# A change to a kernel

A Trainium2 kernel in raw Bass. Each change is traced through the code before it is run; then its result is given, and at the end why.

## The inputs

From the reference program:

~~~python
D_MODEL = 1024
BATCH = 1
SEQ = 512
DEPTH = 2
N_MIXERS = 2
N_A_LAYERS = (DEPTH + 1) // 2
N_B_LAYERS = DEPTH // 2
GDN_HEADS = 8
GDN_DK = 128
GDN_DV = 128
GDN_CONV = 4
GDN_CHUNK = 64
GDN_HK = GDN_HEADS * GDN_DK
GDN_HV = GDN_HEADS * GDN_DV
GDN_IN = 2 * GDN_HK + 2 * GDN_HV + 2 * GDN_HEADS
GDN_CONV_CH = 2 * GDN_HK + GDN_HV
DSW_GROUPS = ((128, 1), (512, 4), (2048, 16))
DSW_N_GROUPS = len(DSW_GROUPS)
DSW_HEADS = 8
DSW_DH = 64
DSW_HG = DSW_HEADS * DSW_DH
DSW_IN = 3 * DSW_N_GROUPS * DSW_HG
REL_BUCKETS = 32
REL_MAX_DIST = 2048
REL_HEADS = DSW_N_GROUPS * DSW_HEADS
FFN_HIDDEN = -(-8 * D_MODEL // (3 * 256)) * 256
RMS_EPS = 1e-6
HEAD_DIM = 64
ROPE_THETA = 10000.0
NORM_EPS = 1e-6
NEG = -1e30
BRANCH_W = D_MODEL // 2
N_BRANCH = 4
NSA_HEADS = BRANCH_W // HEAD_DIM
NSA_KV = 2
NSA_R = NSA_HEADS // NSA_KV
CMP_LEN = 32
CMP_STRIDE = 16
CMP_HIDDEN = 256
SEL_LEN = 64
SEL_TOPK = 16
NSA_WINDOW = 512
SEL_Q_CHUNK = 32
FORCE_BONUS = 1e3
SWA_KV = 2
Q_BLOCK = 128
def setup_inputs(seed=0):
    out = dict(first_inputs(seed))
    for name, value in second_inputs(seed + 1).items():
        if name != "x":
            out[name + "_2"] = value
    return out
def setup_inputs(seed=0):
    import zlib
    import numpy as np
    out = dict(_drawn_inputs(seed))
    spreads = {}
    factors = {'norm_mix': 2.973,
     'gdn_out_norm': 4.472,
     'dsw_q_norm': 27.738,
     'dsw_k_norm': 21.986,
     'swa_sinks_2': 200.0,
     'conv_b_2': 200.0,
     'conv_ln_b_2': 200.0,
     'ffn_conv_b_2': 69.671,
     'norm_ffn': 6.61,
     'rel_bias': 3.225,
     'norm_mix_pre_2': 4.893,
     'norm_mix_post_2': 28.946,
     'norm_ffn_pre_2': 13.969,
     'norm_ffn_post_2': 28.574,
     'nsa_cmp_pos_2': 60.165,
     'conv_ln_g_2': 64.0,
     'pool_scale_2': 11.294,
     'nsa_cmp_w1_2': 2.726}
    for name, (base, spread) in spreads.items():
        noise = np.random.default_rng([zlib.crc32(name.encode()), seed]).standard_normal(out[name].shape)
        drawn = base * np.exp(spread * noise) if base else spread * noise
        out[name] = jnp.asarray(drawn.astype(out[name].dtype))
    for name, factor in factors.items():
        out[name] = (out[name] * factor).astype(out[name].dtype)
    return out
~~~

## The kernel

This version passes the check below. Parts that the changes do not touch are left out, as marked.

~~~python
import math
from contextlib import ExitStack, contextmanager
import numpy as np
import concourse.bass as bass
from concourse import mybir
from concourse.alu_op_type import AluOpType as ALU
F32 = mybir.dt.float32
ACT = mybir.ActivationFunctionType
LOG_AND_EXP, GELU, SILU = 6, 11, 18
NEG_TOP = -3.0e38
AX = mybir.AxisListType
ds = bass.ds
# ... lines 13 to 15 left out
KT = D // P
# ... lines 17 to 33 left out
FT = F1 // P
BW = 512
IN2 = 3608
CMP_LEN, CMP_STRIDE, CMP_HID = 32, 16, 256
NCMP = (S - CMP_LEN) // CMP_STRIDE + 1
# ... lines 39 to 110 left out
class Core:
    def __init__(self, nc, ctx, ins, out):
# ... lines 113 to 117 left out
        self.x_kept = ctx.enter_context(nc.semaphore("residual_kept"))
        self.kept = nc.dram_tensor("residual", (P, KT, S), F32, kind="Internal").ap()
# ... lines 120 to 160 left out
def stream_weights(sp, c, steps, loads, loaded, done, first=0, ahead=0):
# ... lines 162 to 166 left out
def multiply_steps(pe, c, steps, dmas, loaded, done, freed, tiles, kt, weights, moving, ready=None, ready_from=0,
                   first=0, landed=0):
# ... lines 169 to 189 left out
    def vectors(name, ap, half=None):
# ... lines 191 to 205 left out
    loads, at = [], 0
# ... lines 207 to 325 left out
ADA_FIRST = 4
# ... lines 327 to 333 left out
    def __init__(self, c, sems, rows=5, columns=7):
        self.c, self.rows, self.columns = c, rows, columns
        self.spaced, self.multiplied, self.kept, self.turned, self.biased = sems
# ... lines 337 to 378 left out
class Norm:
    def __init__(self, c, sems, diagonal, gain, shift=None, bank=0):
        self.c, self.diagonal, self.gain, self.shift, self.bank = c, diagonal, gain, shift, bank
        self.diagonal_ready, self.spread, self.scaled, self.ready = sems
# ... lines 383 to 393 left out
    def vector(self, dve):
# ... lines 395 to 398 left out
        for k in range(KT):
            nc.vector.scalar_tensor_tensor(c.h[:, k, :], c.x[:, k, :], self.gain(k), c.ps[:, self.bank, :], ALU.mult, ALU.mult
                                           ).then_inc(self.ready if self.shift is None else self.scaled, 1)
NORM_BANK, FFN_BANK, ENERGY_BANK, BUSY_BANK = 3, 7, 1, 2
# ... lines 403 to 452 left out
        self.loaded, self.done, self.freed, self.before = loaded, done, freed, before
# ... lines 454 to 457 left out
    def sync(self, sp, ahead=0):
# ... lines 459 to 484 left out
class SevenProducts:
# ... lines 486 to 495 left out
    def __init__(self, c, sems, hidden, sums_in, sums_hidden, work):
        self.c, self.hidden, self.sums_in, self.sums_hidden, self.work = c, hidden, sums_in, sums_hidden, work
        self.loaded = sems[0:2]
        self.before = 0
        self.folded, self.half_done, self.done, self.combined, self.t_in, self.t_hidden, self.multiplied, self.link = sems[2:10]
# ... lines 501 to 505 left out
        at = {"b11": 0, "b21": 0, "b22": 1, "t3": 1}
# ... lines 507 to 514 left out
    def sync(self, sp, load_in, load_out, ahead=False):
# ... lines 516 to 568 left out
    def whole_products(self, pe, q, s, g, ks, ready=None):
        c, nc, at = self.c, self.c.nc, slice(q * self.HALF, (q + 1) * self.HALF)
# ... lines 571 to 610 left out
    def products(self, pe, s, bank, hidden, k0, kc, begin, end, folds, first=False, ready=None, late=False):
# ... lines 612 to 629 left out
    def tensor(self, pe, ready, second_free=None, whole=False, lead=False):
# ... lines 631 to 640 left out
        with pe.Fori(int(late), self.KH) as i:
            for s in range(2):
                pe.wait_ge(self.loaded[s], self.landed_in(i))
                pe.wait_ge(self.combined, i * 8 + (4 * s + 4))
                if s == 1 and second_free is not None:
# ... lines 646 to 648 left out
    def tensor_out(self, pe):
        with pe.Fori(0, self.PAIRS // 2) as i:
# ... lines 651 to 666 left out
        to, a, b = ((t1, b12, b11), (t2, b22, t1), (b12, b22, b12), (t4, b21, t2))[n]
# ... lines 668 to 687 left out
    def sum_hidden(self, dve, i):
        nc = self.c.nc
        near, far = self.hidden[:, ds(i, 1), :], self.hidden[:, ds(i + self.KH, 1), :]
        b11, b12 = near[:, :, 0:self.HALF], near[:, :, self.HALF:S]
        b21, b22 = far[:, :, 0:self.HALF], far[:, :, self.HALF:S]
        t1, t2, t4 = (self.sums_hidden[:, j, ds(i, 1), :] for j in range(3))
# ... lines 694 to 700 left out
    def combine(self, dve, n, bank, half, full, c1, c2):
# ... lines 702 to 704 left out
        near, far = slice(0, self.HALF), slice(self.HALF, S)
# ... lines 706 to 708 left out
        if self.first_copied is None:
# ... lines 710 to 729 left out
class GroupProducts(SevenProducts):
    A, B, C, D, E, F = 2, 3, 6, 0, 1, 7
    FOLDS, LATE, ROUNDS, SNAPS, SUMS = 20, 8, 12, 6, 19
    GROUPS = FT // 2 - 1
    B_EARLY, D_SUMS, A_EARLY, C_EARLY, A_NEXT, B_NEXT = range(6)
    def __init__(self, c, sems, group_sems, hidden, sums_hidden, extra, combos, snaps):
        super().__init__(c, sems, hidden, None, sums_hidden, snaps[:, 4:6, :].rearrange("p a (t n) -> p (a t) n", t=2))
        self.extra, self.combos, self.snaps = extra, combos, snaps
        self.mixed, self.late_mixed, self.paired, self.snapped, self.gathered, self.x_summed, self.x_back = group_sems
# ... lines 739 to 745 stand in the diff
        return self.x(*of[n]) if n in of else self.combos[:, n - 1, :, :]
    def slot(self, s):
        return self.combos[:, :, :, :].rearrange("p a k n -> p (a k n)") if s else self.c.slots[0]
    def w(self, s, n, k):
        return self.c.slots[s][:, n * D + k * 2 * P:n * D + (k + 1) * 2 * P]
    def bank(self, b, half=None):
        return self.c.ps[:, b, :] if half is None else self.c.ps[:, b, half * self.HALF:(half + 1) * self.HALF]
# ... lines 753 to 764 stand in the diff
        with sp.Fori(1, self.GROUPS // 2) as i:
            for s in range(2):
                sp.wait_ge(self.done, i * 4 + (2 * s + 2))
                for n in range(4):
                    sp.dma_start(tile(s, n), load_in(i * (2 * P) + (s + 1 + n // 2 * self.KH) * P, n % 2)).then_inc(self.loaded[s], 16)
        for i in range(self.PAIRS // 2):
            for j in range(6):
                s, m = j % 2, j // 3
                k0, kc = self.CHUNKS[j % 3]
                if i == 0 and j == 1:
                    sp.wait_ge(self.paired, self.ROUNDS * self.GROUPS + 8)
# ... lines 776 to 783 left out
    def fold_group(self, pool, i, s):
        nc, X, w = self.c.nc, lambda n: self.extra[:, n, :], lambda n, k: self.w(s, n, k)
        made, used = i * (2 * self.FOLDS) + s * self.FOLDS, i * (2 * self.ROUNDS) + s * self.ROUNDS
        def put(to, a, b, op=ALU.add):
            nc.gpsimd.tensor_tensor(to, a, b, op).then_inc(self.mixed, 1)
        pool.wait_ge(self.loaded[s], self.landed_group(i))
        pool.wait_ge(self.late_mixed, i * (2 * self.LATE) + (s + 1) * self.LATE)
        pool.wait_ge(self.paired, used + 1)
        put(X(0), w(1, 1), w(1, 2))
        pool.wait_ge(self.mixed, made + 1)
        put(w(1, 1), w(1, 1), w(1, 3))
        pool.wait_ge(self.paired, used + 3)
        put(X(1), w(0, 0), w(0, 2))
        pool.wait_ge(self.mixed, made + 3)
        put(w(0, 0), w(0, 0), w(2, 0), ALU.subtract)
        pool.wait_ge(self.paired, used + 7)
        put(X(3), w(0, 3), w(2, 3), ALU.subtract)
        pool.wait_ge(self.mixed, made + 4)
        put(X(2), w(0, 2), w(0, 0))
        pool.wait_ge(self.mixed, made + 5)
        put(X(4), w(0, 1), X(3))
        put(X(5), w(0, 2), X(0))
        pool.wait_ge(self.paired, used + 8)
        put(X(6), w(2, 2), w(3, 2))
        put(X(8), w(3, 3), w(1, 1))
        pool.wait_ge(self.mixed, made + 9)
# ... lines 810 to 813 left out
        pool.wait_ge(self.mixed, made + 13)
        put(w(3, 0), w(3, 3), w(2, 0))
        put(X(3), X(5), X(3), ALU.subtract)
        pool.wait_ge(self.mixed, made + 15)
# ... lines 818 to 820 left out
        pool.wait_ge(self.mixed, made + 18)
        put(w(3, 2), X(2), w(3, 2))
    def fold_late(self, engine, unit, i, s):
        X, w = lambda n: self.extra[:, n, :], lambda n, k: self.w(s, n, k)
        made = i * (2 * self.LATE) + (s + 1) * self.LATE
        def put(to, a, b, op=ALU.add):
            unit.tensor_tensor(to, a, b, op).then_inc(self.late_mixed, 1)
        engine.wait_ge(self.mixed, i * (2 * self.FOLDS) + (s + 1) * self.FOLDS)
        put(w(0, 2), w(0, 2), w(1, 2))
        put(w(1, 3), w(3, 3), w(1, 3))
        engine.wait_ge(self.late_mixed, made + 1)
        put(w(1, 2), w(1, 0), w(0, 0))
        engine.wait_ge(self.late_mixed, made + 2)
        put(w(3, 3), w(2, 1), X(7))
        engine.wait_ge(self.late_mixed, made + 3)
        put(w(1, 0), w(1, 0), X(0))
        engine.wait_ge(self.late_mixed, made + 4)
        put(w(2, 1), w(2, 1), X(4), ALU.subtract)
        put(w(1, 2), w(1, 1), w(1, 2))
        engine.wait_ge(self.late_mixed, made + 5)
        put(w(1, 0), w(2, 0), w(1, 0))
    def sum_x(self, dve, ready, kept):
        nc, x, X = self.c.nc, self.x, self.combo
        def put(to, a, b, op=ALU.subtract):
            nc.vector.tensor_tensor(to, a, b, op).then_inc(self.x_summed, 1)
        def negated(to, a, b):
            nc.vector.scalar_tensor_tensor(to, a, -1.0, b, ALU.mult, ALU.subtract).then_inc(self.x_summed, 1)
        dve.wait_ge(ready, KT)
        put(X(1), x(1, 0), x(3, 0))
        put(X(2), x(1, 1), x(2, 1))
        put(X(3), x(2, 1), x(0, 1))
        put(X(4), x(3, 0), x(0, 0))
        dve.wait_ge(self.x_summed, 1)
        put(X(5), x(3, 1), X(1))
        dve.wait_ge(self.x_summed, 2)
        put(X(6), X(2), x(2, 0))
        dve.wait_ge(self.x_summed, 3)
# ... lines 858 to 864 stand in the diff
        put(X(11), x(1, 0), X(6), ALU.add)
# ... lines 866 to 871 stand in the diff
        negated(X(13), X(8), x(0, 1))
        put(X(12), x(3, 1), X(2))
    def sum_x_late(self, dve):
        nc, x, X = self.c.nc, self.x, self.combo
        dve.wait_ge(self.x_summed, 16)
        dve.wait_ge(self.done, 4)
        nc.vector.scalar_tensor_tensor(X(10), x(3, 0), -1.0, x(3, 1), ALU.mult, ALU.subtract).then_inc(self.x_summed, 1)
        nc.vector.tensor_tensor(X(14), x(2, 0), x(2, 1), ALU.add).then_inc(self.x_summed, 1)
    def product(self, bank, half, weights, moving, start=False, stop=False):
# ... lines 881 to 884 left out
    def multiply_group(self, pe, i, s):
        x, X = self.x, self.combo
        W, V = lambda n, k: self.w(s, n, k), lambda n: self.extra[:, n, :]
        mixed = i * (2 * self.FOLDS) + s * self.FOLDS
        late = i * (2 * self.LATE) + (s + 1) * self.LATE
        kept = i * (2 * self.SNAPS) + s * self.SNAPS
        summed = i * (2 * self.SUMS) + s * self.SUMS
        A, B, C, D, E, F = self.A, self.B, self.C, self.D, self.E, self.F
        pe.wait_ge(self.x_summed, 16)
        pe.wait_ge(self.mixed, mixed + 1)
        pe.wait_ge(self.gathered, summed + 6)
        first, _ = self.product(A, 0, W(2, 3), x(3, 1), start=True)
        first.then_inc(self.done, 1)
        self.product(A, 1, V(0), X(3))[1].then_inc(self.paired, 1)
        pe.wait_ge(self.mixed, mixed + 2)
        pe.wait_ge(self.gathered, summed + 8)
        self.product(B, 0, W(2, 2), x(2, 0), start=True)
        self.product(B, 1, W(1, 1), X(4))[1].then_inc(self.paired, 1)
        pe.wait_ge(self.mixed, mixed + 6)
        pe.wait_ge(self.gathered, summed + 11)
        self.product(C, 0, V(2), X(7), start=True)
        self.product(C, 1, V(1), x(0, 1))[1].then_inc(self.paired, 1)
        pe.wait_ge(self.mixed, mixed + 8)
        pe.wait_ge(self.snapped, kept + 1)
        self.product(A, 0, V(4), X(5))
        self.product(A, 1, V(5), X(16))[1].then_inc(self.paired, 1)
        pe.wait_ge(self.mixed, mixed + 11)
        pe.wait_ge(self.snapped, kept + 2)
        self.product(B, 0, V(7), X(6))
        self.product(B, 1, V(8), X(18))[1].then_inc(self.paired, 1)
        pe.wait_ge(self.mixed, mixed + 15)
        pe.wait_ge(self.gathered, summed + 16)
        self.product(D, 0, V(9), x(0, 0), start=True)
        self.product(D, 1, W(3, 0), X(8))[1].then_inc(self.paired, 1)
        pe.wait_ge(self.mixed, mixed + 17)
        pe.wait_ge(self.snapped, kept + 4)
        pe.wait_ge(self.x_summed, 17)
        self.product(A, 0, W(0, 3), X(10))
        self.product(A, 1, V(3), X(1), stop=True)[1].then_inc(self.paired, 1)
        pe.wait_ge(self.mixed, mixed + 20)
        pe.wait_ge(self.snapped, kept + 5)
        pe.wait_ge(self.x_summed, 18)
        self.product(B, 0, W(3, 2), X(14))
        self.product(B, 1, V(6), X(2), stop=True)[1].then_inc(self.paired, 1)
        self.product(C, 0, W(0, 0), X(17))
        self.product(C, 1, W(0, 1), X(9), stop=True)[1].then_inc(self.paired, 1)
        pe.wait_ge(self.late_mixed, late + 7)
        self.product(E, 0, W(1, 2), x(0, 0), start=True)
        self.product(E, 0, W(0, 2), X(15))[1].then_inc(self.paired, 1)
        pe.wait_ge(self.late_mixed, late + 8)
        self.product(E, 1, W(1, 0), x(0, 1))
        self.product(E, 1, W(1, 3), X(12), stop=True)[1].then_inc(self.paired, 1)
        pe.wait_ge(self.snapped, kept + 6)
        self.product(D, 0, W(3, 1), X(11))
        self.product(D, 1, W(2, 0), X(13), stop=True)[1].then_inc(self.paired, 1)
        pe.wait_ge(self.gathered, summed + 18)
        self.product(F, 0, W(2, 1), x(1, 0), start=True)
        self.product(F, 1, W(3, 3), x(1, 1), stop=True)[1].then_inc(self.done, 1)
    def snapshots(self, act, i, s):
        nc = self.c.nc
        paired, kept = i * (2 * self.ROUNDS) + (s + 1) * self.ROUNDS, i * (2 * self.SUMS) + (s + 1) * self.SUMS
        def keep(at, bank):
            nc.scalar.activation(self.snaps[:, at, :], self.bank(bank), ACT.Copy).then_inc(self.snapped, 1)
        act.wait_ge(self.gathered, kept)
        act.wait_ge(self.paired, paired + 1)
        keep(self.A_EARLY, self.A)
        act.wait_ge(self.paired, paired + 2)
        keep(self.B_EARLY, self.B)
        act.wait_ge(self.paired, paired + 3)
        keep(self.C_EARLY, self.C)
        act.wait_ge(self.paired, paired + 4)
        keep(self.A_NEXT, self.A)
        act.wait_ge(self.paired, paired + 5)
        keep(self.B_NEXT, self.B)
        act.wait_ge(self.paired, paired + 6)
        keep(self.D_SUMS, self.D)
    def gather(self, dve, i, s, y0, y1, y2, y3):
        nc, bank, snaps = self.c.nc, self.bank, self.snaps
        near, far = slice(0, self.HALF), slice(self.HALF, S)
        paired, kept = i * (2 * self.ROUNDS) + (s + 1) * self.ROUNDS, i * (2 * self.SNAPS) + s * self.SNAPS
# ... lines 965 to 969 left out
        def put(to, a, b, op=ALU.add):
            nc.vector.tensor_tensor(to, a, b, op).then_inc(self.gathered, 1)
        def split(ap):
            return ap.rearrange("p (t n) -> p t n", t=2)
        dve.wait_ge(self.gathered, made)
        dve.wait_ge(self.snapped, kept + 3)
        put(p16, p16, n25)
        dve.wait_ge(self.snapped, kept + 6)
        put(p11, p11, p18, ALU.subtract)
        dve.wait_ge(self.paired, paired + 7)
        put(e, e, bank(self.A, 1), ALU.subtract)
        dve.wait_ge(self.gathered, made + 2)
        put(p11, p11, bank(self.A, 0), ALU.subtract)
        dve.wait_ge(self.paired, paired + 8)
        put(l, l, bank(self.B, 1))
        dve.wait_ge(self.gathered, made + 4)
        put(n25, p11, bank(self.A, 1))
        put(p16, p16, bank(self.B, 0), ALU.subtract)
        dve.wait_ge(self.gathered, made + 7)
        put(p18, bank(self.B, 1), p16, ALU.subtract)
        put(a23, p16, a23)
        dve.wait_ge(self.paired, paired + 9)
        put(split(y0), split(bank(self.C)), snaps[:, self.C_EARLY:self.A_NEXT + 1, near])
        put(f, f, bank(self.C, 0))
        dve.wait_ge(self.paired, paired + 11)
        put(split(y1), split(bank(self.E)), snaps[:, self.B_EARLY:self.A_EARLY + 1:2, far])
        dve.wait_ge(self.gathered, made + 12)
        put(y1[:, near], y1[:, near], f, ALU.subtract)
        dve.wait_ge(self.paired, paired + 12)
# ... lines 999 to 1001 left out
        dve.wait_ge(self.gathered, made + 14)
# ... lines 1003 to 1005 left out
        dve.wait_ge(self.gathered, made + 18)
        put(y2[:, near], y2[:, near], p2)
COPIES = 16
def first_ffn_weights(c, sp, layer, steps=range(2)):
# ... lines 1010 to 1013 left out
class LayerAhead:
    HALVES = 2 * ADA_FIRST
    def __init__(self, c, ctx, layer, scratch):
        sb = lambda name, shape: ctx.enter_context(c.nc.sbuf_tensor(name, shape, F32))
        self.c, self.layer, self.scratch = c, layer, scratch
        self.scaled = sb("tile_rows", [P, ADA_FIRST, S])
        self.table = sb("bias_table", [BUCKETS + 1, WG * WH])
        self.rows = sb("bias_rows_here", [WH, 4, 256])
    def tile(self, u):
        return self.hidden[:, :, FT // 2 - 4 + 2 * u:FT // 2 - 2 + 2 * u, :]
    def take(self, sems, room, hidden):
        self.hidden = hidden[:, :, :].rearrange("p (a k) n -> p a k n", a=2)
# ... lines 1026 to 1028 left out
        (self.taken, self.link, self.summed, self.biased, self.table_loaded, self.cleared, self.rows_done, self.rows_copied,
         self.rows_stored) = rest
    def load_table(self, act):
        c = self.c
        act.dma_start(self.table[0:BUCKETS, :], c.ins["rel_bias"]).then_inc(self.table_loaded, 16)
        act.dma_start(self.hot[:, :, :], c.const("buckets", BUCKETS + 1).rearrange("b (g n) -> b g n", g=4)).then_inc(self.table_loaded, 16)
# ... lines 1035 to 1039 left out
    def make_rows(self, pe):
        c, nc = self.c, self.c.nc
        pe.wait_ge(self.table_loaded, 32)
# ... lines 1043 to 1056 left out
    def load_half(self, act, half, column):
        tile = columns(self.c.ins["w_ada"][self.layer, :, :], column, 512)
        for a in range(2):
            k = half * (KT // 2) + 2 * a
            act.dma_start(self.tile(half)[:, a, :, :], tile[:, k:k + 2, :]).then_inc(self.half_loaded[half], 16)
    def scale_rows(self, dve, q, u, part):
        c, nc = self.c, self.c.nc
        to = self.scaled[:, ds(q, 1), :]
        if part == 0:
            dve.wait_ge(self.half_loaded[u], q * 32 + 32)
        for at in (2 * part, 2 * part + 1):
            k = 4 * u + at
            row, col = self.tile(u)[:, at // 2, at % 2:at % 2 + 1, :], c.cond[:, k:k + 1]
            if k == 0:
                nc.vector.tensor_scalar(to, row, col, None, ALU.mult).then_inc(self.link, 1)
            else:
                dve.wait_ge(self.link, q * KT + k)
                nc.vector.scalar_tensor_tensor(to, row, col, to, ALU.mult, ALU.add).then_inc(self.link, 1)
        if part == 1:
            dve.wait_ge(self.link, q * KT + (4 * u + 4))
            dve.sem_inc(self.taken, 1)
    def sum_tiles(self, pe):
        c, nc = self.c, self.c.nc
        pe.wait_ge(self.link, KT * ADA_FIRST)
        for j in range(ADA_FIRST):
# ... lines 1082 to 1085 left out
    def add_bias(self, dve):
        c, nc, n = self.c, self.c.nc, 4 * ADA_FIRST
        at, b = 4 * ADA_TILES * self.layer, c.column("b_ada") + 4 * ADA_TILES * self.layer
# ... lines 1089 to 1092 left out
def swiglu(c, layer, ahead=None):
    nc = c.nc
    w_in, w_out = c.ins["w_ffn_in"][layer, :, :], c.ins["w_ffn_out"][layer, :, :]
    with c.nc.sbuf_tensor(f"ffn_hidden{layer}", [P, FT, S], F32) as hidden:
        with c.stage(gate=[P, 2, S], up=[P, 2, S], extra=[P, 10, 2 * P], combos=[P, 8, 2, S // 2], snaps=[P, 6, S],
                     sums_hidden=[P, 3, FT // 2, S // 2]) as (
                block, sems, gate, up, extra, combos, snaps, sums_hidden):
            gated, added, energy_done, energy_kept = sems[10:12] + sems[20:22]
            if ahead is not None:
                ahead.take(sems[22:33], sums_hidden[:, :, :, :], hidden)
            norm = Norm(c, sems[12:16], None, *modulated(c, layer, 1), bank=FFN_BANK)
            stats = RowStats(c, sems[16:20], snaps[:, 0:2, :], snaps[:, 2, :], NORM_BANK)
# ... lines 1105 to 1110 stand in the diff
                    sp.wait_ge(ahead.rows_stored, 64)
                if layer == DEPTH - 1:
                    first_attend_weights(c, sp, 0, ffn.done)
            @block.gpsimd
            def _(pool):
                if ahead is not None:
                    ahead.clear(pool)
                pool.sem_inc(ffn.folded, 4 * FT)
                with pool.Fori(0, ffn.GROUPS // 2) as i:
# ... lines 1120 to 1123 left out
            def _(pe):
                norm.tensor(pe)
                keep_busy(c, pe, 2, 1 if ahead is None else 3)
                if ahead is not None:
                    ahead.make_rows(pe)
                ffn.begin(pe)
                pe.sem_inc(ffn.paired, ffn.ROUNDS)
                pe.sem_inc(ffn.half_done, FT - 1)
                ffn.lead_step(pe, norm.ready)
                pe.wait_ge(ffn.loaded[1], ffn.landed_in(0))
                if ahead is not None:
# ... lines 1135 to 1141 left out
                with pe.Fori(0, ffn.GROUPS // 2) as i:
# ... lines 1143 to 1145 left out
                pe.wait_ge(ffn.gathered, ffn.SUMS * ffn.GROUPS + 17)
                ffn.tensor_out(pe)
                pe.wait_ge(ffn.combined, 4 * FT + 4 * (ffn.PAIRS - 1) + 8)
                if ahead is not None:
# ... lines 1150 to 1154 left out
                    stats.by_tokens(pe, ENERGY_BANK, energy_done)
                keep_busy(c, pe, 0, 2 if ahead is not None else 1)
            @block.scalar
            def _(act):
                if ahead is not None:
# ... lines 1160 to 1175 stand in the diff
                        act.wait_ge(ffn.multiplied, i * 4 + 2)
# ... lines 1177 to 1193 stand in the diff
                act.dma_start(c.x[:, :, :], c.kept).then_inc(ffn.x_back, 16)
                load_table(nc, act, LOG_AND_EXP)
                for m in range(ffn.PAIRS):
                    for t in range(2):
                        act.wait_ge(added, 2 * m + t + 1)
                        stats.square_tile(act, 2 * m + t, t, c.x[:, m + t * ffn.PAIRS, :])
                stats.root(act)
            @block.vector
            def _(dve):
                dve.sem_inc(ffn.late_mixed, ffn.LATE)
                dve.sem_inc(ffn.gathered, ffn.SUMS)
# ... lines 1205 to 1227 stand in the diff
                        dve.wait_ge(gated, i * 4 + (2 * s + t + 3))
                        nc.vector.tensor_tensor(hidden[:, ds(i * 2 + (s + 1 + t * ffn.KH), 1), :], up[:, t, :], gate[:, t, :], ALU.mult
# ... lines 1230 to 1241 stand in the diff
                dve.wait_ge(ffn.gathered, ffn.SUMS * (ffn.GROUPS + 1))
                dve.sem_inc(ffn.combined, 4)
                add = add_gated(c, layer, 5)
                stats.begin(dve)
                dve.wait_ge(ffn.x_back, 16)
# ... lines 1247 to 1255 left out
                if ahead is not None:
# ... lines 1257 to 1264 left out
class DecayRows:
    G, E, B = range(3)
    AB, COLS, VECS = 4, 4, (7, 6)
    def __init__(self, c, sems, st, ring, vec_rows, decay_rows, decay_cols, w_ab, scalars):
# ... lines 1269 to 1273 left out
        self.norm = Norm(c, sems[15:19], None, *modulated(c, 0, 0), bank=NORM_BANK)
# ... lines 1275 to 1277 left out
    def project(self, pe):
        c, nc = self.c, self.c.nc
        pe.wait_ge(c.rows_loaded, 80)
        for k in range(KT):
            pe.wait_ge(self.norm.ready, k + 1)
# ... lines 1283 to 1289 left out
    def load(self, sp, i):
        for half in range(2):
            self.ada.load(sp, self.ring, ADA_FIRST + i, half)
    def modulate(self, pe, i):
        n = ADA_FIRST + i
        at = Modulation.place(n)
# ... lines 1296 to 1304 left out
    def scalar(self, act):
        c, nc, G, E, B = self.c, self.c.nc, self.G, self.E, self.B
        work, stacked, decay_rows, scalars = self.work, self.stacked, self.decay_rows, self.scalars
        link = Links(act, self.links[0])
        self.norm.scalar(act)
# ... lines 1310 to 1335 left out
        link = Links(dve, self.links[1])
# ... lines 1337 to 1367 left out
        self.folded, self.half_done, self.done, self.combined, self.t_in, self.link = sems[2:8]
# ... lines 1369 to 1376 left out
        nc, b, at = self.c.nc, lambda j: self.block(self.c.slots[pair], j), n * 8 + 4 * pair
# ... lines 1378 to 1392 left out
    def multiply(self, pe, n, pair, which, first=False):
        c, nc, at = self.c, self.c.nc, n * 8 + 4 * pair
# ... lines 1395 to 1424 left out
        nc, p, at, step = self.c.nc, self.product, n * 8 + 4 * pair, n * 2 + pair
# ... lines 1426 to 1437 left out
        nc, p, at, step = self.c.nc, self.product, n * 8 + 4 * pair, n * 2 + pair
# ... lines 1439 to 1690 left out
        self.folded, self.half_done, self.fifth_done, self.done, self.combined, self.t_in, self.link, self.finished = sems[2:10]
# ... lines 1692 to 1696 left out
        at = {"b11": 0, "b21": 0, "b22": 1, "t3": 1}
# ... lines 1698 to 1701 left out
        nc, b, at = self.c.nc, lambda j: self.block(self.c.slots[pair % 2], j), 4 * pair
# ... lines 1703 to 1750 left out
        nc, at, p = self.c.nc, 4 * pair, lambda r: self.product(pair, r)
# ... lines 1752 to 1789 left out
def gdn_core(c, layer, st, tu, uu):
# ... lines 1791 to 1793 left out
    with c.stage(levels=[P, LEVELS, HC], masked=[P, 2, S], pairs=[P, 2, S], inner=[P, 2, S], scaled=[P, ADA_LATE, S],
# ... lines 1795 to 1800 left out
        x_back, pool_link, entered = sems[41:44]
        half_loaded, (taken, ada_link, ada_summed, ada_biased, next_cleared) = sems[34:36], sems[36:41]
# ... lines 1803 to 2198 left out
def gated_deltanet(c, layer):
    nc = c.nc
    with ExitStack() as ctx:
# ... lines 2202 to 2207 left out
        with (nc.sbuf_tensor("decay_rows", [BETA_ROWS.stop, 3, S], F32) as rows, nc.sbuf_tensor("decay_cols", [P, TT, 4 * GH], F32) as cols,
              nc.sbuf_tensor("vector_rows", [P, 8, P], F32) as vec_rows, nc.sbuf_tensor("decay_scalars", [GH, 4], F32) as scalars):
# ... lines 2210 to 2236 left out
        at = 4 * max(g - 1, 0)
# ... lines 2238 to 2244 left out
        nc, b, at = self.c.nc, lambda j: self.block(self.c.slots[m % 2], j), 4 * (m - 1)
# ... lines 2246 to 2250 left out
        nc, b, at = self.c.nc, lambda j: self.block(self.c.slots[m % 2], j), 4 * (m - 1)
# ... lines 2252 to 2255 left out
        bank, half = self.PLACE[r]
# ... lines 2257 to 2260 left out
        far, half = name in ("b21", "b22"), name == "b22"
        return self.h_of[m // (WH // 2)][:, k + far * (KT // 2), half * self.HALF:(half + 1) * self.HALF]
    def multiply(self, pe, m, which):
        c, nc, at, g = self.c, self.c.nc, 4 * (m - 1), m // (WH // 2)
# ... lines 2265 to 2286 left out
        nc, p, at = self.c.nc, self.product, 4 * (m - 1)
# ... lines 2288 to 2297 left out
        nc, p, at = self.c.nc, self.product, 4 * (m - 1)
# ... lines 2299 to 2313 left out
def window_attention(c, layer, scratch, biases, o_groups, neg_max, sums, tile):
# ... lines 2315 to 2317 left out
    with c.stage(square=[P, 2, S], root=[P, 2, 8], key_root=[P, S], q_two=[P, 2, S], k_two=[P, 2, S], v_rows=[P, 2, TT, P],
# ... lines 2319 to 2327 left out
        norm = Norm(c, sems[32:36], None, *modulated(c, layer, 0), bank=NORM_BANK)
# ... lines 2329 to 2334 left out
        Q, K, V, SUMS, SCORES, TURNED, OUT = 0, 1, 2, 3, 4, 6, 7
# ... lines 2336 to 2341 left out
        def _(pool):
            def permute(g):
                for k in range(KT):
                    if g == 1:
                        pool.wait_ge(norm.ready, k + 1)
# ... lines 2347 to 2361 left out
        def _(sp):
            def load_half(j, half):
                if j:
                    sp.wait_ge(taken, 2 * (j - 1) + half + 1)
                w = columns(c.ins["w_ada"][1, :, :], (ADA_FIRST + j) * 512, 512)
                sp.dma_start(tile[:, half, :, :], w[:, half * (KT // 2):(half + 1) * (KT // 2), :]).then_inc(half_loaded[half], 16)
            sp.dma_start(c.kept, c.x[:, :, :]).then_inc(c.x_kept, 16)
# ... lines 2369 to 2393 left out
        def _(pe):
            def weights(m, part, k):
                return c.slots[m % 2][:, (part * KT + k) * P:(part * KT + k + 1) * P]
            def project_keys(m, ks):
# ... lines 2398 to 2403 left out
                for k in ks:
                    if m == 0:
                        pe.wait_ge(norm.ready, k + 1)
# ... lines 2407 to 2531 left out
        def _(act):
# ... lines 2533 to 2582 left out
            norm.scalar(act)
# ... lines 2584 to 2606 left out
        def _(dve):
# ... lines 2608 to 2633 left out
            def scale_part(r):
# ... lines 2635 to 2646 left out
                    dve.wait_ge(ada_link, j * KT + k)
                    ins = nc.vector.scalar_tensor_tensor(to, row, col, to, ALU.mult, ALU.add).then_inc(ada_link, 1)
                dve.wait_ge(ada_link, j * KT + 2 * b + 2)
                if b % 2:
                    dve.sem_inc(taken, 1)
                if b == 3:
# ... lines 2653 to 2659 stand in the diff
            seven.combine_early(dve, 1, kept)
            seven.combine_late(dve, 1)
            dve.wait_ge(biases_loaded, 16 * 4 * (P // COPIES))
            for r in range(NR):
                m, b = r // TT, r % TT
# ... lines 2665 to 2681 left out
            at = c.column("b_ada") + 4 * (ADA_TILES + ADA_FIRST)
            nc.vector.tensor_tensor(c.mod[:, 4 * (ADA_TILES + ADA_FIRST):8 * ADA_TILES], raw[:, :], c.vec[:, at:at + 4 * ADA_REST],
# ... lines 2684 to 2686 left out
def window_combine(c, layer, o_groups, neg_max, sums, o):
    nc = c.nc
    WO = 8 * P
    with c.stage(order=[P, WO + 8], mine=[P, 2, TT, 2, WH, TT], weights=[P, WG, TT, WH], top=[P, TT, WH], total=[P, TT, WH],
                 wide=[P, 2, WG, TT, 2, 64], part=[P, 3, S], square=[P, 2, S], sum_of_squares=[P, S]) as (
                block, sems, order, mine, weights, top, total, wide, part, square, sum_of_squares):
        (consts, masked, ordered, dve_link, differed, exped, weighed, widened, spread, scaled, added, pool_added, next_cleared, x_back) = sems[:14]
# ... lines 2694 to 2698 left out
        def _(sp):
            sp.dma_start(order[:, :], c.const("order")).then_inc(consts, 16)
            sp.dma_start(c.x[:, :, :], c.kept).then_inc(x_back, 16)
# ... lines 2702 to 2749 left out
        def _(dve):
            link = Links(dve, dve_link)
            of = (neg_max, sums)
            def group(v, g):
                if g == 0:
                    return of[v][:, 0:32].rearrange("p (h b) -> p b h", h=WH)
                return c.ps[:, g - 1, 0:64].rearrange("p (b v h) -> p v b h", b=TT, v=2)[:, v, :, :]
# ... lines 2757 to 2767 left out
            for g in range(WG):
                nc.vector.tensor_tensor(weights[:, g, :, :], top[:, :, :], group(0, g), ALU.subtract).then_inc(differed, 1)
# ... lines 2770 to 2789 left out
            dve.wait_ge(x_back, 16)
# ... lines 2791 to 2796 left out
        at = SLOT - (n // 2 + 1) * self.kt * P
# ... lines 2798 to 2819 left out
def dilated_attention(c, layer, ahead, scratch):
    nc = c.nc
    with ExitStack() as ctx:
# ... lines 2823 to 2825 left out
        with nc.sbuf_tensor("biases", [P, WH, 4, P], F32) as biases:
# ... lines 2827 to 2831 left out
    at = c.column(name)
# ... lines 2833 to 2836 left out
GROUPS = 2
# ... lines 2838 to 2858 left out
    sems = c.next_sems()
    for s, tile in enumerate(compressed_weights(c)):
        sp.wait_ge(done, FT + 3 * SevenProducts.PAIRS + 1 + s)
        for half in range(2):
# ... lines 2863 to 2870 left out
        self.first_done, self.half_done, self.combined, self.h_summed, self.link, self.folded = sems
# ... lines 2872 to 2883 left out
        nc, b, at = self.c.nc, lambda j: self.block(self.c.slots[slot], j), 4 * q
# ... lines 2885 to 2889 left out
        nc, b, at = self.c.nc, lambda j: self.block(self.c.slots[slot], j), 4 * q
# ... lines 2891 to 2898 left out
        far, half = name in ("b21", "b22"), name == "b22"
        return self.c.h[:, k + far * (KT // 2), half * self.HALF:(half + 1) * self.HALF]
    def multiply(self, pe, q, slot, far_free):
        c, nc, at = self.c, self.c.nc, 4 * q
# ... lines 2903 to 2922 left out
        nc, p, at = self.c.nc, self.product, 4 * q
# ... lines 2924 to 2939 left out
def attend(c, layer, gates, w1, o_nsa, o_swa, sums_in):
# ... lines 2941 to 2963 left out
        at = br * 8 + g * 4
# ... lines 2965 to 2970 left out
    with c.stage(w2=[P, 2, 2, 64], rope=[P, 2, S], band=[P, 2 * P], causal=[P, S],
                 cmpadd=[P, TT * NCMP], cmpmul=[P, TT * NCMP], sinks=[P, DEPTH * 8], minus_sinks=[P, DEPTH * 8],
                 raw=[P, NT, S], turned_q=[P, 7, S], cross=[P, 2, S], blocks=[P, CMP_LEN, 64], fold=[P, 64],
                 hidden=[P, 2, CMP_HID], hidden_t=[P, 2, 2, GROUPS * NCMP], k_all=[P, GROUPS * NCMP],
# ... lines 2975 to 2984 left out
        norm = Norm(c, sems[39:43], None, layer_gain(c, "norm_mix_pre_2", layer), bank=NORM_BANK)
# ... lines 2986 to 2990 left out
        after = c.next_sems()
        ahead = SevenSteps(c, after[CONV_SUMS], (after[LOAD0], after[LOAD1]), None, sums_in, None)
# ... lines 2993 to 3442 left out
        self.folded, self.half_done, self.combined, self.t_in, self.link = sems
# ... lines 3444 to 3465 left out
        to, a, b = of[n]
# ... lines 3467 to 3528 left out
        ahead = BranchProducts(c, c.next_sems(), early, None)
# ... lines 3530 to 3714 left out
    def __init__(self, c, sems, out, gain, square, total, diagonal, next_norm=True):
# ... lines 3716 to 3809 left out
        link = Links(dve, self.link)
# ... lines 3811 to 3908 left out
        link = Links(dve, self.link)
# ... lines 3910 to 3985 left out
        self.folded, self.half_done, self.done, self.combined, self.link, self.first_done, self.first_copied = sems[32:39]
# ... lines 3987 to 3989 left out
        at = (1 - m % 2) * (SLOT // 2)
# ... lines 3991 to 4028 left out
        at = {"b11": b11, "t3": t3, "b21": b21, "b22": b22}
# ... lines 4030 to 4058 left out
    at = (2 * D if n < KT // 2 else 0) + n % 2 * D
    return c.slots[n // 2 % 2][:, at:at + D].rearrange("p (k n) -> p k n", k=KT)
def merge_branches(c, layer, operands, gates, late_room):
# ... lines 4062 to 4065 left out
    with c.stage(square=[P, 2, 3, HS], total=[P, 3, HS], diagonal=[P, 2, HS], work=[P, 3, HS], made=[P, 2, 2, S]) as (
            block, sems, square, total, diagonal, work, made):
        done, freed, gated = sems[2:5]
        kept, taken, squared, crossed, summed, next_cleared, added = sems[6:13]
# ... lines 4070 to 4227 left out
        c, nc, ffn = self.c, self.c.nc, self.out
# ... lines 4229 to 4256 left out
        c, ffn = self.c, self.out
# ... lines 4258 to 4284 left out
        t, half = b // 2, b % 2
# ... lines 4286 to 4299 left out
        late, ahead = self.late_tiles(), len(self.X_BANKS)
# ... lines 4301 to 4340 left out
def conv_ffn(c, layer, late_room, sums_in):
    nc = c.nc
    w_up, w_down = c.ins["ffn_w_up_2"], c.ins["ffn_w_down_2"]
    with c.nc.sbuf_tensor(f"conv_ffn_hidden{layer}", [P, FT, S], F32) as hidden:
        with c.stage(raw=[P, 2, 2, S], u=[P, 2, 2, S], square=[P, 2, 3, S], total=[P, 3, S], root=[P, S],
                     sums_hidden=[P, 3, FT // 2, S // 2], work=[P, 3, S // 2]) as (
# ... lines 4347 to 4434 left out
def second_block(c):
    nc = c.nc
    for layer in range(DEPTH):
        with ExitStack() as ctx:
# ... lines 4439 to 4445 left out
            with nc.sbuf_tensor(f"nsa_gates{layer}", [P, TT, 24], F32) as nsa_gate, \
                    nc.sbuf_tensor(f"compress_w1_{layer}", [P, CMP_LEN // 2, CMP_HID], F32) as w1:
# ... lines 4448 to 4457 left out
def build(nc, ins, out):
    with ExitStack() as ctx:
# ... lines 4460 to 4464 left out
        with nc.sbuf_tensor("tile_ahead", [P, KT, 512], F32) as tile:
# ... lines 4466 to 4478 left out
~~~

## The check

Each version is built for the chip and then run in the instruction-level simulator with its race detector on. The run must end, and the outputs must be finite and agree with the reference within bounds. A version can fail by a data race, a semaphore race, a deadlock, NaN or inf, wrong values, a read of memory that it has not written, or a refusal by the build. The simulator fills memory that was never written with NaN and refuses most reads of bytes that still belong to an earlier tile.

## Change 1, to the kernel above

~~~diff
--- before.py
+++ after.py
@@ -739,7 +739,7 @@
     def x(self, k, t):
         return self.c.h[:, 2 * k:2 * k + 2, t * self.HALF:(t + 1) * self.HALF]
     def combo(self, n):
-        at = {9: 0, 11: 1, 13: 2, 15: 3, 16: 4, 17: 5, 18: 6, 12: 7}
+        at = {9: 0, 11: 1, 15: 2, 16: 3, 17: 4, 18: 5, 13: 6, 12: 7}
         if n in at:
             return self.c.x[:, at[n], :].rearrange("p (k n) -> p k n", k=2)
         of = {10: (3, 0), 14: (2, 1)}
@@ -753,12 +753,12 @@
     def sync(self, sp, load_in, load_out):
         c = self.c
         tile = lambda s, n: c.slots[s][:, n * D:(n + 1) * D].rearrange("p (k n) -> p k n", k=KT)
-        sp.dma_start(c.kept, c.x[:, :, :]).then_inc(c.x_kept, 16)
+        for half in (slice(0, KT // 2), slice(KT // 2, KT)):
+            sp.dma_start(c.kept[:, half, :], c.x[:, half, :]).then_inc(c.x_kept, 16)
         for s in range(2):
             sp.wait_ge(self.loaded[s], self.landed_in(0))
             for n in range(2, 4):
                 sp.dma_start(tile(s, n), load_in((s + 1) * P + self.KH * P, n % 2)).then_inc(self.loaded[s], 16)
-        for s in range(2):
             sp.wait_ge(self.done, s + 3)
             for n in range(2):
                 sp.dma_start(tile(s, n), load_in((s + 1) * P, n)).then_inc(self.loaded[s], 16)
@@ -858,7 +858,7 @@
         put(X(7), x(2, 0), X(3), ALU.add)
         dve.wait_ge(self.x_summed, 4)
         negated(X(8), X(4), x(3, 1))
-        dve.wait_ge(self.c.x_kept, kept)
+        dve.wait_ge(self.c.x_kept, kept + 16)
         dve.wait_ge(self.x_summed, 5)
         put(X(9), x(1, 1), X(5))
         dve.wait_ge(self.x_summed, 6)
@@ -866,6 +866,7 @@
         put(X(15), x(2, 0), X(1))
         negated(X(16), X(3), X(1))
         dve.wait_ge(self.x_summed, 7)
+        dve.wait_ge(self.c.x_kept, kept + 32)
         put(X(17), x(0, 0), X(7))
         negated(X(18), X(4), X(2))
         dve.wait_ge(self.x_summed, 8)
@@ -1105,6 +1106,8 @@
             ffn = GroupProducts(c, sems[0:10], sems[33:40], hidden, sums_hidden, extra, combos, snaps)
             @block.sync
             def _(sp):
+                if ahead is not None:
+                    sp.wait_ge(ahead.table_loaded, 32)
                 ffn.sync(sp, lambda n0, g: columns(w_in, n0 + g * F1, P), lambda n0, k0, kc: columns(w_out, n0, P)[:, k0:k0 + kc, :])
                 if ahead is not None:
                     first_window_weights(c, sp, ffn.done)
@@ -1160,16 +1163,13 @@
                     ahead.load_table(act)
                 norm.scalar(act)
                 if ahead is not None:
-                    ahead.load_half(act, 0, 0)
-                    ahead.load_half(act, 1, 0)
                     ahead.keep_rows(act)
                 load_table(nc, act, SILU)
                 for s in range(2):
                     act.wait_ge(ffn.done, s + 3)
+                    if ahead is not None:
+                        ahead.load_half(act, s, 0)
                     nc.scalar.activation(gate[:, s, :], ffn.whole_bank(s, 0), ACT.Silu).then_inc(gated, 1)
-                if ahead is not None:
-                    act.wait_ge(ahead.taken, 1)
-                    ahead.load_half(act, 0, 512)
                 def group(i, s, load=False):
                     ffn.snapshots(act, i, s)
                     if s == 0:
@@ -1177,17 +1177,15 @@
                     act.wait_ge(ffn.gathered, i * (2 * ffn.SUMS) + ((s + 1) * ffn.SUMS + 10))
                     nc.scalar.activation(gate[:, 0, :], gate[:, 0, :], ACT.Silu).then_inc(gated, 1)
                     if load:
-                        act.wait_ge(ahead.taken, i * 2 + (s + 2))
-                        ahead.load_half(act, 1 - s, i * 512 + 512 * (s + 1))
+                        act.wait_ge(ahead.taken, i * 2 + (s + 1))
+                        ahead.load_half(act, s, i * 512 + 512)
                     act.wait_ge(ffn.gathered, i * (2 * ffn.SUMS) + ((s + 2) * ffn.SUMS))
                     nc.scalar.activation(gate[:, 1, :], gate[:, 1, :], ACT.Silu).then_inc(gated, 1)
                 if ahead is not None:
-                    with act.Fori(0, ADA_FIRST // 2) as i:
+                    with act.Fori(0, ADA_FIRST - 1) as i:
                         for s in range(2):
                             group(i, s, True)
-                    group(ADA_FIRST // 2, 0, True)
-                    group(ADA_FIRST // 2, 1)
-                with act.Fori(0 if ahead is None else ADA_FIRST // 2 + 1, ffn.GROUPS // 2) as i:
+                with act.Fori(0 if ahead is None else ADA_FIRST - 1, ffn.GROUPS // 2) as i:
                     for s in range(2):
                         group(i, s)
                 act.wait_ge(ffn.done, FT + 2)
@@ -1205,23 +1203,20 @@
                 dve.sem_inc(ffn.link, 4 * FT)
                 dve.sem_inc(ffn.combined, 4 * FT + 4)
                 norm.vector(dve)
-                ffn.sum_x(dve, norm.ready, 64 if ahead is None else 32)
+                ffn.sum_x(dve, norm.ready, 64 if ahead is None else 16)
                 for s in range(2):
                     dve.wait_ge(gated, s + 1)
                     nc.vector.tensor_tensor(hidden[:, s * ffn.KH, :], ffn.whole_bank(s, 1), gate[:, s, :], ALU.mult
                                             ).then_inc(ffn.multiplied, 1)
-                    if ahead is not None:
-                        ahead.scale_rows(dve, 0, 0, s)
                 ffn.sum_x_late(dve)
                 if ahead is not None:
                     dve.wait_ge(ahead.rows_done, 1)
                 ffn.sum_hidden(dve, 0)
                 def group(i, s, rows=False):
-                    q, u = (i + 1, 0) if s else (i, 1)
                     ffn.fold_late(dve, nc.vector, i, s)
                     if rows:
-                        ahead.scale_rows(dve, q, u, 0)
-                        ahead.scale_rows(dve, q, u, 1)
+                        ahead.scale_rows(dve, i, s, 0)
+                        ahead.scale_rows(dve, i, s, 1)
                     ffn.gather(dve, i, s, gate[:, 0, :], up[:, 0, :], gate[:, 1, :], up[:, 1, :])
                     for t in range(2):
                         dve.wait_ge(ffn.gathered, i * (2 * ffn.SUMS) + ((s + 1) * ffn.SUMS + 17))
@@ -1230,12 +1225,9 @@
                                                 ).then_inc(ffn.multiplied, 1)
                     ffn.sum_hidden(dve, i * 2 + (s + 1))
                 if ahead is not None:
-                    with dve.Fori(0, ADA_FIRST - 1) as i:
+                    with dve.Fori(0, ADA_FIRST) as i:
                         for s in range(2):
                             group(i, s, True)
-                    group(ADA_FIRST - 1, 0, True)
-                    dve.wait_ge(ahead.link, KT * ADA_FIRST)
-                    group(ADA_FIRST - 1, 1)
                 with dve.Fori(0 if ahead is None else ADA_FIRST, ffn.GROUPS // 2) as i:
                     for s in range(2):
                         group(i, s)
@@ -2653,7 +2645,7 @@
                     dve.sem_inc(ada_summed, 1)
             norm.vector(dve)
             dve.wait_ge(norm.ready, KT)
-            dve.wait_ge(c.x_kept, 48)
+            dve.wait_ge(c.x_kept, 64)
             seven.sum_group(dve, nc.vector, 0, seven.t_in)
             dve.wait_ge(gain_ready, 1)
             normalise(0)
~~~

### Trace

1. The hunks, in order.
- `combo`: the slots in `c.x` become 9:0, 11:1, 15:2, 16:3, 17:4, 18:5, 13:6, 12:7.
- `sync`: one store to `c.kept` becomes two, each `.then_inc(c.x_kept, 16)`. The two loops over `s` are merged.
- `sum_x`: the wait becomes `kept + 16`, and `kept + 32` is added before X(17).
- `swiglu` sync: `sp.wait_ge(ahead.table_loaded, 32)` is added ahead of the stores.
- `swiglu` scalar: `load_half` moves behind `ffn.done`. In groups it loads half `s` at column `i * 512 + 512`. The Fori split moves to 3.
- `swiglu` vector: `sum_x` base goes 32 to 16 with `ahead`. `scale_rows` takes `(i, s)`, and the peeled groups and the link wait go.
- `window_attention`: the `x_kept` wait goes 48 to 64.

2. Combo slots. Slots 0 to 3 take X(9), X(11), X(15) and X(16). Slots 4 to 7 take X(17), X(18), X(13) and X(12). The first four are written between the two x_kept waits. X(17), X(18), X(13) and X(12) follow the second wait. The eight names keep eight distinct slots, and X(10) and X(14) stay in the (3,0) and (2,1) entries. The slot split matches the halves `slice(0, 4)` and `slice(4, 8)` of KT = 8. All reads by `multiply_group` go through `combo` and follow `x_summed` 16, whose number of increments is unchanged. The mapping closes.

3. Totals of x_kept. With `ahead`, the old target was 32 after one 16-count store, so 16 stood there on entry. Two stores now bring it to 48. The window stage's single store brings it to 64, which matches its new wait. The later FFN starts from base 64, the default passed, and waits for 80 and 96. The old target 64 was 48 + 16, so this base is consistent too. The absolute totals close.

4. Does the intermediate target identify the first store? The sync queue runs
`sp.dma_start(c.kept[:, half, :], c.x[:, half, :]).then_inc(c.x_kept, 16)`
twice, with no wait between. Both are in flight and both raise `c.x_kept`. In the first FFN the semaphore starts at 16 and the vector queue waits for 32. Each store covers 128 partitions, and its 16 increments arrive one by one as SDMA engines finish. The Trainium skill's DMA page states that two DMAs in flight on one semaphore can satisfy the first one's threshold with increments of the second, before the first has fully landed. It also says completion is not FIFO per issuing engine.
A concrete count: 15 engines finish store 1, one engine is late, and one engine finishes its part of store 2. The total is 16 + 15 + 1 = 32. `dve.wait_ge(self.c.x_kept, kept + 16)` passes, though one engine may still read `c.x[:, 0:4, :]`.

5. Does another line order that late read? After the wait the vector queue waits on `x_summed` 5 and writes `put(X(9), x(1, 1), X(5))` into `c.x[:, 0, :]`. `x_summed` is raised only by vector instructions. `norm.ready` reports norm work, not the store. The next x_kept wait, `kept + 32`, stands after X(9), X(11), X(15) and X(16). Nothing between store and write carries the first store's own completion. The wait of 32 can therefore be met by different mixtures of the two stores' increments, and the protected overwrite is exposed with it. The final target 48 is sound, since it needs all 32 increments. The same hole recurs at target 80 in the later FFN.

6. Is the merged weight loop a cycle? For s = 0: wait `loaded[0]`, load n = 2, 3, wait `done` 3, load n = 0, 1. For s = 1 the n = 2, 3 loads now follow `done` 3. The lead products of slot 0 are issued by `ffn.lead_step(pe, norm.ready)` before the groups, and the scalar queue already waits for `done` 3 on those products. The body of `lead_step` is left out, but its first tiles are the ones `landed_in(0)` announces, loaded ahead. Group 0 with s = 0 needs only slot 0's four tiles. No printed edge makes `done` 3 depend on slot 1's later tiles.

7. Table wait. `act.dma_start` in `load_table` raises `table_loaded` twice by 16, and `ahead.load_table(act)` stands ahead of `norm.scalar`. It needs nothing of the sync queue in the printed lines. The new wait asks for the whole 32, so here shared increments are harmless.

8. Row tiles. FT = 22, so `tile(0)` is hidden 7 and 8 in both halves, `tile(1)` is 9 and 10. First loads are q = 0. In the scalar loop i = 0, s = 0 waits `taken` 1 and loads q = 1 into half 0; i = 0, s = 1 waits 2. The last, i = 2, s = 1, waits 6 and loads column 1536, q = 3. The vector side scales (q, u) = (0,0), (0,1) up to (3,1), and raises `taken` after each, so the order matches. `half_loaded[u]` reaches q * 32 + 32 as one tile pair completes, the next pair being held by `taken`. Those waits are exact.

9. Hidden overlap. A group writes hidden `i * 2 + s + 1` and 11 above it. Indices 1 to 6 are written for i = 0 to 2. At i = 3, s = 0, index 7 is written after `scale_rows(3, 0)` finished, because its part 1 waits on link. At s = 1, index 8 is written, also in tile 0. Indices 9 and 10 wait for i = 4, after q = 3 of tile 1. The removed link wait of 32 is covered: part 1 of (3,1) waits for 3 * 8 + 8 = 32. GROUPS = 10 gives five loop trips; 3 + 2 on the scalar queue and 4 + 1 on the vector queue fit.

10. Weighing. The remap, totals, row-tile schedule and loop counts hold. The split store leaves an intermediate wait on a semaphore with two DMAs in flight, unsupported by any other edge. That wait is met first, in the first FFN, ahead of any output effect. The expected failure is a semaphore race at `kept + 16`. A data race on `c.x[:, 0:4, :]` is its companion, and a pass would need the check to treat the two stores as completing in order.

Verdict before the run: it fails with a semaphore race (chance of passing: 17 in 100).

### Result

The version failed with a semaphore race.

~~~text
SemaphoreRace: DVE (I-5562) waits for semaphore $111 residual_kept >= 32, which can be met by SP (I-4325) (incremented it to 32) and also by SP (I-4326) (incremented it to 48): on hardware the wait may pass after either.
~~~

## Trying a fix

Steps 4 and 5 found this: DVE's wait for `residual_kept` >= 32 is `kept + 16` from 16, and SP's I-4325 and I-4326 are the unordered half stores. The second store must follow the first's full count, so `sync` needs that base.

~~~diff
--- before.py
+++ after.py
@@ -751,9 +751,11 @@
     def bank(self, b, half=None):
         return self.c.ps[:, b, :] if half is None else self.c.ps[:, b, half * self.HALF:(half + 1) * self.HALF]
-    def sync(self, sp, load_in, load_out):
+    def sync(self, sp, kept, load_in, load_out):
         c = self.c
         tile = lambda s, n: c.slots[s][:, n * D:(n + 1) * D].rearrange("p (k n) -> p k n", k=KT)
-        for half in (slice(0, KT // 2), slice(KT // 2, KT)):
-            sp.dma_start(c.kept[:, half, :], c.x[:, half, :]).then_inc(c.x_kept, 16)
+        near, far = slice(0, KT // 2), slice(KT // 2, KT)
+        sp.dma_start(c.kept[:, near, :], c.x[:, near, :]).then_inc(c.x_kept, 16)
+        sp.wait_ge(c.x_kept, kept + 16)
+        sp.dma_start(c.kept[:, far, :], c.x[:, far, :]).then_inc(c.x_kept, 16)
         for s in range(2):
             sp.wait_ge(self.loaded[s], self.landed_in(0))
@@ -1109,5 +1111,6 @@
                 if ahead is not None:
                     sp.wait_ge(ahead.table_loaded, 32)
-                ffn.sync(sp, lambda n0, g: columns(w_in, n0 + g * F1, P), lambda n0, k0, kc: columns(w_out, n0, P)[:, k0:k0 + kc, :])
+                ffn.sync(sp, 64 if ahead is None else 16,
+                         lambda n0, g: columns(w_in, n0 + g * F1, P), lambda n0, k0, kc: columns(w_out, n0, P)[:, k0:k0 + kc, :])
                 if ahead is not None:
                     first_window_weights(c, sp, ffn.done)
~~~

The second store's increments now come after all 16 of the first, so 32 and 80 identify the first half; 48 and 96 still need both. No total changes. The SP wait depends only on its own earlier store, so no cycle appears. The remaining risk is a second fault hidden by the first: the moved row-tile loads or the merged weight loop, whose surrounding lines are partly left out. The printed counts there agree. Chance of passing: 82 in 100.

The patched version passed the check.

The run confirms that the ordered stores pass the check, moved loads included; the patched version was not run on a chip. The patch cures the fault and gives up the overlap of the two stores; SP's later weight loads also wait behind the first. Two wordings are too strong. "must follow" is one choice: a semaphore per store would also do. "only on its own earlier store" leaves out the count already there on entry: 16, and 64 in the later FFN.

## Why change 1 failed

The deciding rule is that a wait for at least a count is safe from an increment it did not count if that increment is ordered after the wait, or after the increments it counted. By the Trainium skill's DMA page, two stores in flight on one semaphore give neither order. Before the change one store raised it, and the wait asked for its full count.

By the same page a chip could be harmed too: the residual saved in `c.kept` may contain combination data. Not run.

The trace in hindsight. The verdict was right. Step 4 decided it, and step 5 showed that no other printed wait between the store and the write of X(9) carries the first store's completion. The result confirms step 3's entry value of 16. The later hole at 80 follows from base 64, but the message does not name it; the patched version closes it with the same wait, since `sync` is given that base. Step 6 rests on the omitted body of `lead_step`, and its words "loaded ahead" are inferred: `sync` waits for `landed_in(0)` before its own first weight load. That the patched version passes with the merged weight loop, the table wait and the row-tile schedule unchanged shows, for the check only, that none of these makes it fail.

To carry over. When one DMA is split into several on the same semaphore, check every wait at an intermediate total. Of the waits on that semaphore, only one for the total of all DMAs in flight proves that any one of them has finished, unless each is given its own semaphore, or the increments that a wait does not count are ordered after that wait or after the ones it counts.
